# A change to a kernel

A Trainium2 kernel in raw Bass. Each change is traced through the code before it is run; then its result is given, and at the end why.

## The inputs

From the reference program:

~~~python
D_MODEL = 1024
BATCH = 1
SEQ = 512
DEPTH = 1
SSM_HEADDIM = 64
SSM_HEADS = 16
SSM_INNER = SSM_HEADS * SSM_HEADDIM
SSM_GROUPS = 2
SSM_HPG = SSM_HEADS // SSM_GROUPS
SSM_STATE = 64
CONV_K = 4
CHUNK = 128
CONV_DIM = SSM_INNER + 2 * SSM_GROUPS * SSM_STATE
ATT_HEADS = 8
ATT_HEADDIM = 128
ATT_INNER = ATT_HEADS * ATT_HEADDIM
Q_BLOCK = 128
N_BRANCHES = 2
EPS = 1e-6
IN_SPLITS = (SSM_INNER, CONV_DIM, SSM_HEADS, ATT_INNER, ATT_INNER, ATT_INNER, ATT_INNER, ATT_HEADS, N_BRANCHES * D_MODEL)
IN_COLS = int(sum(IN_SPLITS))
DEPTH_2 = 2
N_A = DEPTH_2 // 2
N_B = DEPTH_2 - N_A
N_HEADS = 16
HEAD_DIM = D_MODEL // N_HEADS
CONV_W = 31
FFN_DIM = 2816
FFN_CONV_W = 3
PLE_DIM = 256
LN_EPS = 1e-5
DN_ALPHA = (2.0 * DEPTH_2) ** 0.25
DN_BETA = (8.0 * DEPTH_2) ** -0.25
_drawn_inputs = setup_inputs
def setup_inputs(seed=0):
    out = dict(first_inputs(seed))
    for name, value in second_inputs(seed + 1).items():
        if name != "x":
            out[name + "_2"] = value
    return out
def setup_inputs(seed=0):
    import zlib
    import numpy as np
    out = dict(_drawn_inputs(seed))
    spreads = {}
    factors = {'b_ada': 8.0,
     'norm_w': 4.372,
     'conv_b': 25.32,
     'd_skip': 200.0,
     'ssm_norm_w': 6.897,
     'b_gate': 29.973,
     'a_pw1_b_2': 8.0,
     'a_dw_b_2': 6.556,
     'a_ln_g_2': 75.281,
     'a_ln_b_2': 70.806,
     'a_pw2_b_2': 24.338,
     'ffn_conv_b_2': 8.0}
    for name, (base, spread) in spreads.items():
        noise = np.random.default_rng([zlib.crc32(name.encode()), seed]).standard_normal(out[name].shape)
        drawn = base * np.exp(spread * noise) if base else spread * noise
        out[name] = __import__('jax').numpy.asarray(drawn.astype(out[name].dtype))
    for name, factor in factors.items():
        out[name] = (out[name] * factor).astype(out[name].dtype)
    return out
~~~

## The kernel

This version passes the check below. Parts that the changes do not touch are left out, as marked.

~~~python
from contextlib import ExitStack
import numpy as np
import concourse.bass as bass
from concourse import mybir
F32 = mybir.dt.float32
F32R = mybir.dt.float32r
BF16 = mybir.dt.bfloat16
ACT = mybir.ActivationFunctionType
ALU = mybir.AluOpType
AX_X = mybir.AxisListType.X
P = 128
D = 1024
T = 512
KC = D // P
NT = T // P
SSM_HEADS, SSM_P, SSM_N, SSM_GROUPS = 16, 64, 64, 2
SSM_INNER = SSM_HEADS * SSM_P
HPG = SSM_HEADS // SSM_GROUPS
# ... lines 19 to 22 left out
SB_HEADS, SB_DIM = 16, 64
# ... lines 24 to 29 left out
PLE = 256
PC = PLE // P
# ... lines 32 to 46 left out
STAGES = [("xbc", XBC_C // 2), ("q", 4), ("z", 4), ("k", 4), ("ssm_out", 8), ("v", 4), ("za", 4), ("att_out", 8),
          ("w_out", 4), ("pw1", 8), ("pw2", 4), ("gate0", 4), ("up0", FC), ("down0", 4 * DOWN_S),
          ("q1", 4), ("k1", 4), ("v1", 4), ("wo", 4), ("gate1", 4), ("up1", FC), ("down1", 4 * DOWN_S)]
SLOT0, GROUP0 = {}, {}
# ... lines 51 to 56 left out
COUNT = dict(STAGES)
# ... lines 58 to 66 left out
class Step:
    def __init__(self, first, turn=0):
        self.first, self.turn = first, turn
    def val(self, mul=1, add=0):
        return mul * self.first + add + 2 * mul * self.turn
    def half(self, mul=1, add=0):
# ... lines 73 to 75 left out
class Chain:
    def __init__(self, eng, sem):
        self.eng, self.sem, self.base, self.k = eng, sem, 0, 0
    def did(self, ins):
        ins.then_inc(self.sem, 1)
        self.k += 1
    def settle(self, but=0):
        self.eng.wait_ge(self.sem, self.base + self.k - but)
def steps(eng, chain, n, per, body, head=0, tail=0):
# ... lines 85 to 94 left out
    if turns > 0:
        with eng.Fori(0, turns) as t:
            for i in range(2):
                one(Step(head + i, t))
# ... lines 99 to 102 left out
def build(nc, w, w_ada, w_small, w_ple, p_t, x_t, par, out):
    with ExitStack() as ctx:
        KB = 1024
        base = (nc.sbuf_base + 31) // 32 * 32
        def at(name, kb, shape, dt=F32):
            return nc.alloc_sbuf_tensor_at(name, shape, dt, offset=base + int(kb * KB))
        def sem(name):
            return ctx.enter_context(nc.semaphore(name))
        X = at("X", 0, [P, KC, T])
        H = at("H", 16, [P, KC, T], F32R)
        L = at("L", 32, [P, KC, T], F32R)
# ... lines 114 to 116 left out
        A = 96
        TT = at("TT", 188, [P, 4, T])
        CS = at("CS", 196, [P, T])
        MISC = 198
        ADA = [at(f"ADA{k}", (A + 12 * k) if k < 6 else (16, 32)[k - 6], [P, 3 * D]) for k in range(KC)]
        ADAS = at("ADAS", A + 72, [P, 3 * D])
# ... lines 123 to 125 left out
        XD = at("XD", A + 36, [P, NT, SSM_INNER])
        XDD = at("XDD", A + 52, [P, NT, SSM_INNER])
        ST = at("ST", A + 68, [P, 3, T])
        SELE = at("SELE", A + 68, [P, HPG, P], F32R)
        BTOK = at("BTOK", A + 74, [P, NT, P])
        CBM = at("CBM", A + 76, [P, 2, T])
        MT = at("MT", A + 80, [P, 2, T])
        SM = at("SM", A + 84, [P, 4, T])
        ZS = at("ZS", A + 36, [P, KC, T])
        YHS = at("YHS", A + 36, [P, KC, T], F32R)
        YH = at("YH", A + 68, [P, KC, T], F32R)
        YL = at("YL", A + 20, [P, KC, T], F32R)
# ... lines 138 to 154 stand in the diff
        CVB = at("CVB", A + 60, [P, 1, T])
        DW = at("DW", A + 62, [P, 2, PE_TAPS * KC], F32R)
        DWC = at("DWC", A + 66, [P, 2, 2, PE_TAPS])
        HCH = at("HCH", A + 68, [P, 2, PAD + T], F32R)
        HCL = at("HCL", A + 73, [P, 2, PAD + T], F32R)
        FH = at("FH", A + 0, [P, FC, T], F32R)
        FL = at("FL", A + 44, [P, FC, T], F32R)
        PPL = at("PPL", A + 88, [P, PC, T], F32R)
        PWR = at("PWR", A + 36, [P, PC, D])
# ... lines 164 to 170 stand in the diff
        o = int(o * 32 + 1) / 32
        def small(name, shape, dt=F32):
            nonlocal o
            t = at(name, o, shape, dt)
            n = int(np.prod(shape[1:])) * (2 if dt == BF16 else 4)
            o += (n + 31) // 32 * 32 / KB
            return t
        IDENT = small("IDENT", [P, P])
# ... lines 179 to 184 left out
        GX = small("GX", [P, KC])
        CSIL = small("CSIL", [P, KC])
# ... lines 187 to 199 left out
        PS = ctx.enter_context(nc.psum_tensor("PS", [P, 8, T], F32))
# ... lines 201 to 209 left out
        par_in, x_in, sw_in, c_ready = sem("par_in"), sem("x_in"), sem("sw_in"), sem("c_ready")
        ada_in = [sem(f"ada_in{k}") for k in range(KC)]
        const_ready = sem("const_ready")
        act_own, dve_own, pool_own = sem("act_own"), sem("dve_own"), sem("pool_own")
        raw_in = [sem("raw_in0"), sem("raw_in1")]
        w_hi, w_lo = sem("w_hi"), sem("w_lo")
        slot_done = sem("slot_done")
        bank_free = sem("bank_free")
        sw_hi, sw_lo = sem("sw_hi"), sem("sw_lo")
        ada_sum, ada_ps, ada_ready = sem("ada_sum"), sem("ada_ps"), sem("ada_ready")
        sq_ready, sq_used, std_ready = sem("sq_ready"), sem("sq_used"), sem("std_ready")
        t_ready, hi_ready, h_ready = sem("t_ready"), sem("hi_ready"), sem("h_ready")
        sum_ready, mean_ready, cen_ready = sem("sum_ready"), sem("mean_ready"), sem("cen_ready")
        xc_ready = sem("xc_ready")
        dt_ps, dt_u, dt_e, dt_w, dt_l, dt_x, dt_d, dt_rows = (sem(s) for s in (
            "dt_ps", "dt_u", "dt_e", "dt_w", "dt_l", "dt_x", "dt_d", "dt_rows"))
        tok_ps, tok_ready, bt_ps, bt_ready, cb_ps, cb_ready = (sem(s) for s in (
            "tok_ps", "tok_ready", "bt_ps", "bt_ready", "cb_ps", "cb_ready"))
        xt_ps, xt_used, e_ps, e_exp, ce_ready, st_ps, st_ready = (sem(s) for s in (
            "xt_ps", "xt_used", "e_ps", "e_exp", "ce_ready", "st_ps", "st_ready"))
        seg_ps, seg_ready, seg_exp, mt_ready, y_ps, y_used = (sem(s) for s in (
            "seg_ps", "seg_ready", "seg_exp", "mt_ready", "y_ps", "y_used"))
        zs_ready, yz_ready = sem("zs_ready"), sem("yz_ready")
        sig_ready = sem("sig_ready")
        lg_ready, nm_ready, p_exp, pn_ready, tr_ready, pt_ready, pv_done, ot_ready = (sem(s) for s in (
            "lg_ready", "nm_ready", "p_exp", "pn_ready", "tr_ready", "pt_ready", "pv_done", "ot_ready"))
        za_ready, ya_ready, ya_hi, ya_lo = (sem(s) for s in ("za_ready", "ya_ready", "ya_hi", "ya_lo"))
        mg_ready, mg_hi, mg_lo = sem("mg_ready"), sem("mg_hi"), sem("mg_lo")
        hc_hi, hc_lo, dw_hi, dwc_ready, dg_ready, cp_ps = (sem(s) for s in (
            "hc_hi", "hc_lo", "dw_hi", "dwc_ready", "dg_ready", "cp_ps"))
        sele_ready = sem("sele_ready")
        cs_ready, csx_hi, csx_lo = sem("cs_ready"), sem("csx_hi"), sem("csx_lo")
        ple_in, ple_hi, ple_lo, pg_ready, pg_used = (sem(s) for s in (
            "ple_in", "ple_hi", "ple_lo", "pg_ready", "pg_used"))
        gc_ready, sl_ready, ff_hi, ff_lo = (sem(s) for s in ("gc_ready", "sl_ready", "ff_hi", "ff_lo"))
# ... lines 245 to 252 stand in the diff
        LN_OF = {N_CONV: 0, N_MIX0: 1, N_OUT0: 2, N_MIX1: 3, N_OUT1: 4}
        SIG0, _n = {}, 0
        for s in ("ssm_out", "att_out", "pw1", "gate0", "gate1"):
            SIG0[s] = _n
            _n += COUNT[s]
        K_PART = [range(0), range(0, 4), range(4, 8), range(0)]
        GATE_LAG = 3
        def ple_bank(layer, j):
            return 2 * ((GROUP0[f"gate{layer}"] + 1) % 2) if j % 2 else 6
        SB_OFF = {0: 0, 1: T, 3: T + 3 * P, 2: 2 * T}
        SB_PARTS = (slice(T, SBC), slice(0, T))
        block = ctx.enter_context(nc.Block())
        @block.gpsimd
        def _(pool):
# ... lines 267 to 274 left out
            for c, v in ((MEANC, 1.0 / D), (ONEC, 1.0), (NEGC, -1.0), (EPS_LN, LN_EPS), (EPS_RMS, RMS_EPS)):
                own.did(nc.gpsimd.memset(c, v))
            own.did(nc.gpsimd.memset(SGN[0:32], 1.0))
            own.settle()
            own.did(nc.gpsimd.memset(SGN[32:64], -1.0))
            own.settle()
# ... lines 281 to 290 left out
            def diagonals(s):
                p = s.odd()
                pool.wait_ge(dwc_ready, s.val(1, 1))
                for part in range(2):
                    for k in range(PE_TAPS):
                        ins = nc.gpsimd.tensor_scalar(DG[:, p, part, k, :], IDENT[:], DWC[:, p, part, k:k + 1], None,
                                                      ALU.mult)
                ins.then_inc(dg_ready, 1)
# ... lines 299 to 321 left out
        def _(pe):
# ... lines 323 to 327 left out
            def slot(s, stage, units, ready=None, last=True, mul=1, part=0, ks=KC, group=None):
# ... lines 329 to 332 left out
                if part == 0 and not (isinstance(s.val(), int) and s.val(1, GROUP0[stage]) < 2):
                    pe.wait_ge(bank_free, s.val(1, GROUP0[stage] - 1))
# ... lines 335 to 342 left out
            def gemm(stage, units, ready=None):
                def one(s):
                    first = isinstance(s.val(), int) and s.val() == 0
                    slot(s, stage, units, ready if first else None)
                steps(pe, None, COUNT[stage], 0, one, head=2 if stage == "xbc" else 1 if ready else 0)
            def slot_step(i, stage, units):
                j, k = divmod(i, KC)
                p, b = (SLOT0[stage] + j) % 2, (GROUP0[stage] + j) % 2
                if k == 0:
                    pe.wait_ge(w_lo, SLOT0[stage] + j + 1)
                    pe.wait_ge(bank_free, GROUP0[stage] + j - 1)
# ... lines 354 to 359 left out
            hl, ylh = (H, L), (YH, YL)
            def normed(n):
                return h_ready, lambda k: KC * n + k + 1
            def token_major(stage):
                def one(s):
# ... lines 365 to 367 left out
                    for k in range(KC):
                        wh, wl = WH[:, p, k::KC, :], WL[:, p, k::KC, :]
                        for c in range(NT):
                            cc = slice(c * P, (c + 1) * P)
                            ps = PS[:, 2 * b + c // 2, (c % 2) * 2 * P:(c % 2 + 1) * 2 * P]
                            nc.tensor.matmul(ps, H[:, k, cc], wh, start=k == 0 and c % 2 == 0, stop=False,
                                             skip_group_check=True)
                            nc.tensor.matmul(ps, H[:, k, cc], wl, start=False, stop=False, skip_group_check=True)
                            mm = nc.tensor.matmul(ps, L[:, k, cc], wh, start=False, stop=k == KC - 1,
                                                  skip_group_check=True)
# ... lines 378 to 401 left out
            def xt(i):
                c, half = divmod(i, 2)
# ... lines 404 to 429 left out
            for g in range(SSM_GROUPS):
                r = slice(g * SSM_N, (g + 1) * SSM_N)
                for c in range(NT):
                    cc = slice(c * P, (c + 1) * P)
# ... lines 434 to 460 left out
            def y(h):
# ... lines 462 to 469 left out
                for c in range(NT):
                    cc = slice(c * P, (c + 1) * P)
# ... lines 472 to 474 left out
                    if c:
                        mm = nc.tensor.matmul(ps, ST[g * 64:g * 64 + 64, c - 1, r * 64:r * 64 + 64],
                                              CE[g * 64:g * 64 + 64, r, cc], start=False, stop=True,
                                              skip_group_check=True)
# ... lines 479 to 492 left out
            def logits(i):
                h, qb = divmod(i, NT)
                n = (qb + 1) * P
                if i < 2:
                    pe.wait_ge(bank_free, GROUP0["v"] + COUNT["v"])
# ... lines 498 to 501 left out
                nc.tensor.matmul(ps[:, 0:n], QK[:, h, qb * P:n], QK[:, KC + h, 0:n], start=False, stop=False,
                                 skip_group_check=True)
                nc.tensor.matmul(ps[:, 0:n], SEL[:, 32 + h:33 + h].to_broadcast([P, P]), CSX[:, 0:n], start=False,
                                 stop=True, skip_group_check=True).then_inc(lg_ready, 1)
# ... lines 506 to 541 left out
            def pw1(s):
                first = isinstance(s.val(), int) and s.val() == 0
# ... lines 544 to 551 left out
            def feed_forward(layer, n_mix, n_out):
                gate = f"gate{layer}"
                def ple(j):
                    if j >= 2:
                        pe.wait_ge(pg_used, KC // 2 * layer + j - 1)
                    for u in range(2):
                        m = 2 * j + u
                        for k in range(PC):
                            mm = product(PS[:, ple_bank(layer, j) + u, :], WPH[:, k, m * P:(m + 1) * P],
                                         WPL[:, k, m * P:(m + 1) * P], PPH[:, k, :], PPL[:, k, :], k == 0, k == PC - 1)
# ... lines 562 to 568 left out
                for j in range(COUNT[gate]):
# ... lines 570 to 572 left out
                gemm(f"up{layer}", (hl, hl))
# ... lines 574 to 583 left out
            gemm("q1", (hl, hl), normed(N_OUT0))
            gemm("k1", (hl, hl))
            token_major("v1")
            def zs(h):
                pb, c = (h % 2) * 64, h // 2
                r = slice(pb, pb + 64)
                if h == 0:
                    pe.wait_ge(bank_free, GROUP0["v1"] + COUNT["v1"])
                if h >= 2:
                    pe.wait_ge(a_ready, h - 1)
                flat = PS[:, 4 * (h % 2):4 * (h % 2) + 3, :].rearrange("p b t -> p (b t)")
# ... lines 595 to 602 stand in the diff
                if h == 0:
                    pe.wait_ge(tri_ready, 1)
                flat = PS[:, 4 * (h % 2):4 * (h % 2) + 3, :].rearrange("p b t -> p (b t)")
                for ex, ready in ((EXH[h % 2], sp_hi), (EXL[h % 2], sp_lo)):
                    pe.wait_ge(ready, 2 * h + 1)
                    for kc in (1, 2, 3, 0):
                        if kc == 0:
                            pe.wait_ge(ready, 2 * h + 2)
                        for jc in range(kc, NT):
                            o = SB_OFF[kc] + (jc - kc) * P
                            w = T - jc * P
                            lhs = TRIR[:, 0:P] if kc == jc else TRIR[:, P:P + 1].to_broadcast([P, P])
                            mm = nc.tensor.matmul(flat[:, o:o + w], lhs, ex[:, SB_OFF[jc]:SB_OFF[jc] + w],
                                                  start=False, stop=True, skip_group_check=True)
                mm.then_inc(tri_done, 1)
            def sb_values(h):
# ... lines 619 to 628 stand in the diff
                if i < SB_HEADS:
                    zs(i)
                if 1 <= i <= SB_HEADS:
# ... lines 632 to 638 stand in the diff
            own = Chain(act, act_own)
            a = nc.scalar.activation
            tables = nc.scalar.preload_act_table_set
            def split_hi(s, mul, g):
                if isinstance(s.val(), int) and s.val(mul, g) >= NSLOTS:
                    return
                p = s.odd(mul, g)
                act.wait_ge(raw_in[p], 16 * s.half(mul, g) + 16)
                if not (isinstance(s.val(), int) and s.val(mul, g) < 2):
                    act.wait_ge(slot_done, s.val(mul, g - 1))
                a(WH[:, p], RAW[:, p], ACT.Copy).then_inc(w_hi, 1)
            def slots(stage, body, per=0, tail=0, head=0):
                g0 = SLOT0[stage]
                def one(s):
                    split_hi(s, 1, g0 + 1)
                    body(s, s.odd(1, GROUP0[stage]))
                steps(act, own, COUNT[stage], per, one, tail=tail, head=head)
            def evacuated(s, stage):
                act.wait_ge(slot_done, s.val(1, SLOT0[stage] + 1))
            def squares(n, src, ready=None):
# ... lines 659 to 666 left out
                a(TT[:, 2, :], NB, ACT.Sqrt, bias=EPS_LN if n in LN_OF else EPS_RMS).then_inc(std_ready, 1)
            def norm_hi(n, dst, hi, bias=None, func=ACT.Identity, ms=range(KC)):
                for m in ms:
                    act.wait_ge(t_ready, KC * n + m + 1)
                    if bias is None:
                        a(hi[:, m, :], dst[:, m, :], ACT.Copy).then_inc(hi_ready, 1)
                    else:
                        a(hi[:, m, :], dst[:, m, :], func, bias=bias(m))
                        a(dst[:, m, :], dst[:, m, :], func, bias=bias(m)).then_inc(hi_ready, 1)
# ... lines 676 to 679 left out
            a(AEXP[0:SSM_HEADS], PAR[0:SSM_HEADS, PCOL["a_log"]:PCOL["a_log"] + 1], ACT.Exp).then_inc(c_ready, 1)
            act.wait_ge(sw_in, 16)
            a(SWH[:], SWR[:], ACT.Copy).then_inc(sw_hi, 1)
# ... lines 683 to 687 left out
            for m in range(KC):
                act.wait_ge(t_ready, m + 1)
                a(H[:, m, :], XN[:, m, :], ACT.Identity, bias=ADAV[:, m:m + 1], scale=GX[:, m:m + 1])
                a(XN[:, m, :], XN[:, m, :], ACT.Identity, bias=ADAV[:, m:m + 1],
                  scale=GX[:, m:m + 1]).then_inc(hi_ready, 1)
            def xbc(s, p):
                if s.first == COUNT["xbc"] - 1:
                    split_hi(Step(0), 1, SLOT0["q"] + 1)
                act.wait_ge(bank_free, s.val(1, GROUP0["xbc"] + 1))
# ... lines 697 to 701 left out
            a(SM[0:SMALL, 1, :], SM[0:SMALL, 1, :], ACT.Exp).then_inc(dt_e, 1)
            act.wait_ge(dt_w, 1)
            a(SM[0:SMALL, 3, :], SM[0:SMALL, 2, :], ACT.Ln).then_inc(dt_l, 1)
            act.wait_ge(bt_ps, 1)
            a(BTOK[:].rearrange("p c n -> p (c n)"), PS[:, 4, :], ACT.Copy).then_inc(bt_ready, 1)
            act.wait_ge(cs_ready, 1)
            a(CSX[0:64], CS[0:64], ACT.Copy).then_inc(csx_hi, 1)
            act.wait_ge(dt_x, 1)
            a(SM[0:SSM_HEADS, 1, :], SM[0:SSM_HEADS, 1, :], ACT.Exp).then_inc(dt_d, 1)
            act.wait_ge(cb_ps, 2)
            for g in range(SSM_GROUPS):
                a(CBM[:, g, :], PS[:, 4 + g, :], ACT.Copy).then_inc(cb_ready, 1)
            for r in range(HPG):
                act.wait_ge(e_ps, r + 1)
                a(EL[:, r, :], PS[:, 6 + r % 2, P - 1::P], ACT.Exp)
                a(CE[:, r, :], PS[:, 6 + r % 2, :], ACT.Exp).then_inc(e_exp, 1)
            def copy(stage, dst, m0, scale):
                def body(s, p):
                    evacuated(s, stage)
                    act.wait_ge(bank_free, s.val(1, GROUP0[stage]))
                    a(rows(dst, s.val(2, m0), 2), PS[:, 2 * p:2 * p + 2, :], ACT.Copy,
                      scale=scale).then_inc(bank_free, 1)
                return body
# ... lines 725 to 729 left out
            for h in range(SSM_HEADS):
# ... lines 731 to 735 left out
                a(MT[:, h % 2, :], MT[:, h % 2, :], ACT.Exp).then_inc(seg_exp, 1)
            def z(s, p):
                evacuated(s, "z")
                act.wait_ge(bank_free, s.val(1, GROUP0["z"]))
# ... lines 740 to 744 left out
            def gates(stage, bias0, name):
                def body(s, p):
                    evacuated(s, stage)
                    a(TT[:, p, :], PS[:, 2 * p + 1, :], ACT.Sigmoid,
                      bias=dcol(name, s.val(1, bias0))).then_inc(sig_ready, 1)
# ... lines 750 to 769 left out
            def p_turned(i):
# ... lines 771 to 774 left out
                a(PT[:, 0:qb + 1, qb * P:(qb + 1) * P],
                  PS[:, 6, 0:(qb + 1) * P].rearrange("p (k q) -> p k q", q=P), ACT.Copy).then_inc(pt_ready, 1)
            n = NT * FOX_HEADS
            def za(j):
                act.wait_ge(slot_done, SLOT0["za"] + j + 1)
                act.wait_ge(bank_free, GROUP0["za"] + j)
                b = (GROUP0["za"] + j) % 2
                a(ZA[:, 2 * j:2 * j + 2, :], PS[:, 2 * b:2 * b + 2, :], ACT.Silu).then_inc(bank_free, 1)
            def gated_hi(m):
                act.wait_ge(ya_ready, m + 1)
                a(YH[:, m, :], QK[:, m, :], ACT.Copy).then_inc(ya_hi, 1)
# ... lines 786 to 807 left out
            def att_out(s, p):
                gates("att_out", KC, "b_gate")(s, p)
                act.wait_ge(mg_ready, s.val(1, 1))
                a(rows(MH, s.val(), 1), rows(P1, s.val(), 1), ACT.Copy).then_inc(mg_hi, 1)
            slots("att_out", att_out)
            slots("w_out", lambda s, p: None)
            act.wait_ge(bank_free, GROUP0["w_out"] + COUNT["w_out"])
# ... lines 815 to 819 left out
            def split_ple_hi(layer):
                act.wait_ge(ple_in, 32 * (layer + 1))
                a(WPH[:], PWR[:], ACT.Copy)
                a(PPH[:], PR[:], ACT.Copy).then_inc(ple_hi, 1)
            tables("sigmoid_and_others")
            a(DW[:, 0, :], col("dw_w", 0, PE_TAPS * KC), ACT.Copy).then_inc(dw_hi, 1)
            def pw1(s, p):
                gates("pw1", KC, "pw1_b")(s, p)
                act.wait_ge(bank_free, s.val(1, GROUP0["pw1"] + 1))
                q = s.odd()
                a(HCH[:, q:q + 1, :], rows(HC, s.val(), 1), ACT.Copy).then_inc(hc_hi, 1)
# ... lines 831 to 835 left out
            norm_hi(N_CONV, CV, YH, lambda m: col("ln_b", m), ACT.Silu)
            split_ple_hi(0)
            slots("pw2", lambda s, p: None)
            def feed_forward(layer, n_mix, n_out):
                def ple(j):
                    act.wait_ge(pg_ready, KC // 2 * layer + j + 1)
                    b = ple_bank(layer, j)
                    a(PO[:, 2 * j:2 * j + 2, :], PS[:, b:b + 2, :], ACT.Copy).then_inc(pg_used, 1)
# ... lines 844 to 851 left out
                def gate_body(s, p):
                    evacuated(s, gate)
                    act.wait_ge(bank_free, s.val(1, GROUP0[gate]))
                    a(TT[:, 0:2, :], PS[:, 2 * p:2 * p + 2, :], ACT.Sigmoid).then_inc(sig_ready, 1)
                tables("sigmoid_and_others")
                slots(gate, gate_body)
                up = f"up{layer}"
                def up_body(s, p):
                    act.wait_ge(gc_ready, s.val(1, FC * layer + 1))
                    a(TT[:, p, :], TT[:, 3, :], ACT.Silu).then_inc(sl_ready, 1)
                    act.wait_ge(bank_free, s.val(1, GROUP0[up] + 1))
                    a(rows(FH, s.val(), 1), TT[:, 3:4, :], ACT.Copy).then_inc(ff_hi, 1)
                tables("silu_and_others")
                slots(up, up_body)
                down = f"down{layer}"
                def down_one(s):
                    for part in range(DOWN_S):
                        split_hi(s, DOWN_S, SLOT0[down] + part + 1)
                steps(act, own, 4, 0, down_one, tail=2 if layer else 0)
# ... lines 871 to 906 stand in the diff
            for m in range(KC):
                act.wait_ge(t_ready, KC * N_OUT1 + m + 1)
                a(X[:, m, :], X[:, m, :], ACT.Identity, bias=col("out_b", KC + m)).then_inc(out_ready, 1)
        @block.vector
        def _(dve):
            own = Chain(dve, dve_own)
            v = nc.vector
            acc, tmp = TT[:, 2, :], TT[:, 3, :]
            def split_lo(s, mul, g):
# ... lines 916 to 919 left out
                v.tensor_tensor(WL[:, p], RAW[:, p], WH[:, p].bitcast(F32), ALU.subtract).then_inc(w_lo, 1)
            def slots(stage, body, per=0, tail=0, head=0):
                g0 = SLOT0[stage]
                def one(s):
                    split_lo(s, 1, g0 + 1)
                    body(s, s.odd(1, GROUP0[stage]))
                steps(dve, own, COUNT[stage], per, one, tail=tail, head=head)
            def evacuated(s, stage, mul=1, more=0):
                dve.wait_ge(slot_done, s.val(mul, SLOT0[stage] + 1 + more))
            def free(s, stage, ins):
                ins.then_inc(bank_free, 1)
            def earlier_free(s, stage):
                dve.wait_ge(bank_free, s.val(1, GROUP0[stage]))
            def norm_out(n, src, dst, g, hi=None, lo=None, ms=range(KC)):
                if 0 in ms:
                    dve.wait_ge(std_ready, n + 1)
                    own.did(v.reciprocal(acc, acc))
                    own.settle()
                def low(m):
                    dve.wait_ge(hi_ready, KC * n + m + 1)
                    v.tensor_tensor(lo[:, m, :], dst[:, m, :], hi[:, m, :].bitcast(F32),
                                    ALU.subtract).then_inc(h_ready, 1)
# ... lines 942 to 948 left out
            def center(n, src):
                dve.wait_ge(mean_ready, LN_OF[n] + 1)
                for m in range(KC):
                    v.tensor_tensor(src[:, m, :], src[:, m, :], MB, ALU.subtract).then_inc(cen_ready, 1)
# ... lines 953 to 958 left out
            v.tensor_tensor(SWL[:], SWR[:], SWH[:].bitcast(F32), ALU.subtract).then_inc(sw_lo, 1)
            for k in range(KC):
# ... lines 961 to 972 left out
                for part in ADA_PARTS if k == KC - 1 else (0,):
                    cc = slice(part * D, (part + 1) * D) if k == KC - 1 else slice(0, 3 * D)
                    ins = v.scalar_tensor_tensor(ADAS[:, cc], ADA[k][:, cc], CSIL[:, k:k + 1], ADAS[:, cc], ALU.mult,
                                                 ALU.add)
                    if k == KC - 1:
                        ins.then_inc(ada_sum, 1)
# ... lines 979 to 981 left out
            def modulation(part):
                cc = slice(part * KC, (part + 1) * KC)
# ... lines 984 to 992 left out
            for m in range(KC):
                dve.wait_ge(hi_ready, m + 1)
                v.tensor_tensor(L[:, m, :], XN[:, m, :], H[:, m, :].bitcast(F32), ALU.subtract).then_inc(h_ready, 1)
# ... lines 996 to 998 left out
            for g in range(SSM_GROUPS):
                ins = v.tensor_copy(SELE[:, :, g * 64:g * 64 + 64], sel[:, g, :].unsqueeze(2).to_broadcast([P, HPG, 64]))
            ins.then_inc(sele_ready, 1)
            def xbc(s, p):
                evacuated(s, "xbc")
                for tap in range(CONV_K):
                    d = tap
                    for u in range(2):
# ... lines 1007 to 1012 left out
                        else:
                            ins = v.scalar_tensor_tensor(dst[:, :, d:T], ps[:, :, 0:T - d], w_, dst[:, :, d:T],
# ... lines 1015 to 1052 left out
            for c in range(NT):
                cc = slice(c * P, (c + 1) * P)
# ... lines 1055 to 1071 left out
            for i in range(2 * NT):
                c, half = divmod(i, 2)
                dve.wait_ge(xt_ps, i + 1)
                ps = PS[:, 6 + i % 2, :].rearrange("p (h d) -> p h d", d=SSM_P)
                hs = slice(half * 8, half * 8 + 8)
# ... lines 1077 to 1080 left out
                ins = scaled(XD, 1)
                if c < NT - 1:
                    own.did(ins)
                    ins = scaled(XDD, 2)
# ... lines 1085 to 1188 left out
            def att_out(s, p):
                earlier_free(s, "att_out")
                dve.wait_ge(sig_ready, s.val(1, SIG0["att_out"] + 1))
                ins = v.tensor_tensor(TT[:, p:p + 1, :], PS[:, 2 * p:2 * p + 1, :], TT[:, p:p + 1, :], ALU.mult)
# ... lines 1193 to 1200 left out
            def w_out(s, p):
                evacuated(s, "w_out")
                for u in range(2):
# ... lines 1204 to 1206 left out
                    ins = v.scalar_tensor_tensor(x, PS[:, 2 * p + u:2 * p + u + 1, :], g, x, ALU.mult, ALU.add)
# ... lines 1208 to 1224 left out
            def pw1(s, p):
# ... lines 1226 to 1236 left out
                for n, k in enumerate(range(PE_TAPS, DW_K)):
# ... lines 1238 to 1246 left out
                    if n == 2:
                        dve.wait_ge(hc_hi, s.val(1, 1))
                        v.tensor_tensor(HCL[:, q:q + 1, :], hc, HCH[:, q:q + 1, :].bitcast(F32),
                                        ALU.subtract).then_inc(hc_lo, 1)
# ... lines 1251 to 1269 left out
            def split_ple_lo(layer):
                dve.wait_ge(ple_hi, layer + 1)
                own.did(v.tensor_tensor(WPL[:], PWR[:], WPH[:].bitcast(F32), ALU.subtract))
                v.tensor_tensor(PPL[:], PR[:], PPH[:].bitcast(F32), ALU.subtract).then_inc(ple_lo, 1)
# ... lines 1274 to 1281 left out
            def added(stage, mul=1, more=0, first=1.0):
                def body(s, p):
# ... lines 1284 to 1286 left out
                    if first == 1.0:
                        ins = v.tensor_tensor(x, x, ps, ALU.add)
                    else:
                        ins = v.scalar_tensor_tensor(x, x, first, ps, ALU.mult, ALU.add)
                    free(s, stage, ins)
                    dve.wait_ge(bank_free, s.val(1, GROUP0[stage] + 1))
# ... lines 1293 to 1299 left out
            def feed_forward(layer, n_mix, n_out, g_out):
# ... lines 1301 to 1303 left out
                def gate_body(s, p):
                    dve.wait_ge(sig_ready, s.val(1, SIG0[gate] + 1))
                    dve.wait_ge(pg_used, s.val(1, COUNT[gate] * layer + 1))
# ... lines 1307 to 1309 left out
                    free(s, gate, v.scalar_tensor_tensor(x, x, ALPHA, TT[:, 0:2, :], ALU.mult, ALU.add))
                slots(gate, gate_body, per=1)
                up = f"up{layer}"
                def up_body(s, p):
                    evacuated(s, up)
# ... lines 1315 to 1318 left out
                    for d in range(FCONV_K):
                        w_ = dcol("fconv_w", s.val(1, (layer * FCONV_K + FCONV_K - 1 - d) * FC))
                        if d == 0:
                            own.did(v.tensor_scalar(c, gate_ps, w_, dcol("fconv_b", s.val(1, layer * FC)), ALU.mult,
                                                    ALU.add))
                            own.settle()
                        else:
                            ins = v.scalar_tensor_tensor(c[:, :, d:T], gate_ps[:, :, 0:T - d], w_, c[:, :, d:T],
                                                         ALU.mult, ALU.add)
                            if d == FCONV_K - 1:
                                ins.then_inc(gc_ready, 1)
                            else:
                                own.did(ins)
                                own.settle()
                    dve.wait_ge(sl_ready, s.val(1, FC * layer + 1))
                    free(s, up, v.tensor_tensor(c, TT[:, p:p + 1, :], PS[:, 2 * p:2 * p + 1, :], ALU.mult))
                    dve.wait_ge(ff_hi, s.val(1, FC * layer + 1))
                    v.tensor_tensor(rows(FL, s.val(), 1), c, rows(FH, s.val(), 1).bitcast(F32),
                                    ALU.subtract).then_inc(ff_lo, 1)
                slots(up, up_body, per=FCONV_K - 1, head=1)
                own.did(v.memset(acc, 0.0))
                down = f"down{layer}"
                def down_one(s):
                    for part in range(DOWN_S):
                        split_lo(s, DOWN_S, SLOT0[down] + part + 1)
                    added(down, DOWN_S, DOWN_S - 1)(s, s.odd(1, GROUP0[down]))
                steps(dve, own, 4, 2, down_one, tail=2 if layer else 0)
                ln_front(n_out)
                if layer == 0:
                    norm_out(n_out, X, X, g_out, H, L)
# ... lines 1349 to 1364 stand in the diff
                                        ALU.subtract).then_inc(sp_lo, 1)
# ... lines 1366 to 1376 stand in the diff
                if s.first == 2:
                    split_ple_lo(1)
                else:
                    own.did(v.memset(STAT[:, 0, 0:1], 0.0))
            slots("wo", wo, per=3, head=COUNT["wo"])
            feed_forward(1, N_MIX1, N_OUT1, lambda m: col("out_g", KC + m))
def _unit(w, m, k0=0):
# ... lines 1384 to 1387 left out
def _slots(i):
# ... lines 1389 to 1391 left out
    both = lambda a, b: [(_unit(a, j), _unit(b, j)) for j in range(a.shape[1] // P)]
# ... lines 1393 to 1395 left out
    parts = [pairs(cut(XBC0, XBC)), pairs(cut(Q0, D)), pairs(cut(Z0, D)), pairs(cut(K0, D)),
             both(i["w_proj_ssm"], cut(G0, D)), pairs(cut(V0, D)), pairs(cut(ZA0, D)), both(i["w_proj_att"], cut(G0 + D, D)),
             pairs(i["w_out"]), both(pw1[:, 0:D], pw1[:, D:2 * D]), pairs(i["a_pw2_w_2"][0])]
# ... lines 1399 to 1446 left out
~~~

## The check

Each version is built for the chip and then run in the instruction-level simulator with its race detector on. The run must end, and the outputs must be finite and agree with the reference within bounds. A version can fail by a data race, a semaphore race, a deadlock, NaN or inf, wrong values, a read of memory that it has not written, or a refusal by the build. The simulator fills memory that was never written with NaN and refuses most reads of bytes that still belong to an earlier tile.

## Change 1, to the kernel above

~~~diff
--- before.py
+++ after.py
@@ -138,17 +138,21 @@
         P1 = at("P1", A + 0, [P, KC, T])
         QK = at("QK", A + 52, [P, 2 * KC, T])
         VTOK_F = at("VTOK_F", A + 20, [P, NT, D])
-        VTOK = at("VTOK", A + 0, [P, NT, D])
         YLA = at("YLA", A + 52, [P, KC, T], F32R)
         PT = at("PT", A + 84, [P, NT, T])
         ZA = at("ZA", A + 36, [P, KC, T])
         MH = at("MH", A + 36, [P, KC, T], F32R)
         ML = at("ML", A + 20, [P, KC, T], F32R)
         SBC = sum(T - P * k for k in range(NT))
-        EX = [at(f"EX{i}", A + 36 + 5 * i, [P, SBC]) for i in range(2)]
-        EXH = [at(f"EXH{i}", A + 16 + 5 * i, [P, SBC], F32R) for i in range(2)]
-        EXL = [at(f"EXL{i}", A + 26 + 5 * i, [P, SBC], F32R) for i in range(2)]
-        AT = [at("AT0", A + 46, [P, SBC]), at("AT1", A + 84, [P, SBC])]
+        KS = at("KS", A + 0, [P, SB_HEADS, T], F32R)
+        QHH = at("QHH", A + 32, [P, SB_HEADS, T], F32R)
+        QL = at("QL", A + 64, [P, KC, T], F32R)
+        VTOK = at("VTOK", A + 80, [P, NT, D])
+        SYH = at("SYH", A + 0, [P, KC, T], F32R)
+        SYL = at("SYL", A + 64, [P, KC, T], F32R)
+        EX = [at(f"EX{i}", o, [P, SBC]) for i, o in enumerate((16, 21, 192))]
+        EXH = [at(f"EXH{i}", 26 + 5 * i, [P, SBC], F32R) for i in range(2)]
+        EXL = [at(f"EXL{i}", 36 + 5 * i, [P, SBC], F32R) for i in range(2)]
         HC = at("HC", A + 0, [P, KC, PAD + T])
         CV = at("CV", A + 20, [P, KC, T])
         DG = at("DG", A + 36, [P, 2, 2, PE_TAPS, P], F32R)
@@ -164,7 +168,7 @@
         WPH = at("WPH", A + 44, [P, PC, D], F32R)
         WPL = at("WPL", A + 52, [P, PC, D], F32R)
         PR = at("PR", A + 60, [P, PC, T])
-        PPH = at("PPH", A + 64, [P, PC, T], F32R)
+        PPH = at("PPH", A + 84, [P, PC, T], F32R)
         PO = at("PO", A + 0, [P, KC, T])
         PAR = at("PAR", MISC, [P, NPAR])
         o = MISC + NPAR * 4 / KB
@@ -245,8 +249,9 @@
         tri_ready = sem("tri_ready")
         sz_ps, sz_exp, sp_ready, sp_hi, sp_lo = (sem(s) for s in (
             "sz_ps", "sz_exp", "sp_ready", "sp_hi", "sp_lo"))
-        tri_done, a_ready, sb_pv, so_ready = (sem(s) for s in ("tri_done", "a_ready", "sb_pv", "so_ready"))
+        tri_done, a_ready, sb_pv = (sem(s) for s in ("tri_done", "a_ready", "sb_pv"))
         so_hi, so_lo = sem("so_hi"), sem("so_lo")
+        qk_hi = sem("qk_hi")
         out_ready, out_done = sem("out_ready"), sem("out_done")
         ADA_PARTS = (1, 0, 2)
         N_X, N_SSM, N_FINAL, N_CONV, N_MIX0, N_OUT0, N_MIX1, N_OUT1 = range(8)
@@ -595,8 +600,11 @@
                 for kc in (0, 1, 3, 2):
                     w = T - kc * P
                     reg = flat[:, SB_OFF[kc]:SB_OFF[kc] + w]
-                    nc.tensor.matmul(reg, QK[r, KC + c, kc * P:(kc + 1) * P], QK[r, c, kc * P:T], start=kc != 3,
-                                     stop=True, skip_group_check=True)
+                    kk = slice(kc * P, (kc + 1) * P)
+                    nc.tensor.matmul(reg, KS[:, h, kk], QHH[:, h, kc * P:T], start=kc != 3, stop=True,
+                                     skip_group_check=True)
+                    nc.tensor.matmul(reg, KS[r, h, kk], QL[r, c, kc * P:T], start=False, stop=True,
+                                     skip_group_check=True)
                     mm = nc.tensor.matmul(reg[:, 0:P], IDB[:], M_SB[:], start=False, stop=True, skip_group_check=True)
                 mm.then_inc(sz_ps, 1)
             def tri(h):
@@ -619,10 +627,10 @@
                 pb = (h % 2) * 64
                 pe.wait_ge(a_ready, h + 1)
                 if h >= 2:
-                    pe.wait_ge(so_ready, h - 1)
+                    pe.wait_ge(so_lo, h - 1)
                 for kc in range(NT):
                     mm = nc.tensor.matmul(PS[pb:pb + 64, 4 * (h % 2) + 3, kc * P:T], VTOK[:, kc, h * 64:h * 64 + 64],
-                                          AT[h % 2][:, SB_OFF[kc]:SB_OFF[kc] + T - kc * P], start=kc == 0,
+                                          EX[h % 3][:, SB_OFF[kc]:SB_OFF[kc] + T - kc * P], start=kc == 0,
                                           stop=True, skip_group_check=True)
                 mm.then_inc(sb_pv, 1)
             for i in range(SB_HEADS + 2):
@@ -632,7 +640,7 @@
                     tri(i - 1)
                 if i >= 2:
                     sb_values(i - 2)
-            gemm("wo", (ylh, ylh), (so_lo, lambda k: k + 1))
+            gemm("wo", ((SYH, SYL), (SYH, SYL)), (so_lo, lambda k: max(2 * k + 2, SB_HEADS - 1)))
             feed_forward(1, N_MIX1, N_OUT1)
         @block.scalar
         def _(act):
@@ -871,36 +879,48 @@
                 squares(n_out, X, (cen_ready, KC * LN_OF[n_out]))
             feed_forward(0, N_MIX0, N_OUT0)
             norm_hi(N_OUT0, X, H, lambda m: col("out_b", m))
-            slots("q1", copy("q1", QK, 0, float(SB_DIM ** -0.5)))
-            slots("k1", copy("k1", QK, KC, 1.0))
+            def q1_hi(s, p):
+                evacuated(s, "q1")
+                for u in range(2):
+                    for half in range(2):
+                        ins = a(QHH[64 * half:64 * half + 64, 4 * s.first + u:4 * s.first + 4:2, :],
+                                PS[64 * u:64 * u + 64, 2 * p:2 * p + 2, :], ACT.Copy, scale=float(SB_DIM ** -0.5))
+                ins.then_inc(qk_hi, 1)
+            def k1_hi(s, p):
+                evacuated(s, "k1")
+                for u in range(2):
+                    ins = a(KS[64 * u:64 * u + 64, 4 * s.first + u:4 * s.first + 4:2, :],
+                            PS[64 * u:64 * u + 64, 2 * p:2 * p + 2, :], ACT.Copy)
+                ins.then_inc(qk_hi, 1)
+            slots("q1", q1_hi, head=COUNT["q1"])
+            slots("k1", k1_hi, head=COUNT["k1"])
+            act.wait_ge(bank_free, GROUP0["v1"])
             slots("v1", v_copy("v1", VTOK))
             tables("natural_log_exp_and_others")
             def weights(h):
                 flat = PS[:, 4 * (h % 2):4 * (h % 2) + 3, :].rearrange("p b t -> p (b t)")[:, 0:SBC]
                 act.wait_ge(tri_done, h + 1)
-                if h >= 2:
-                    act.wait_ge(sb_pv, h - 1)
-                a(AT[h % 2][:], flat, ACT.Exp).then_inc(a_ready, 1)
-            for i in range(SB_HEADS):
-                ex = EX[i % 2]
-                flat = PS[:, 4 * (i % 2):4 * (i % 2) + 3, :].rearrange("p b t -> p (b t)")[:, 0:SBC]
-                act.wait_ge(sz_ps, i + 1)
-                own.did(a(ex[:], flat, ACT.Abs))
-                own.settle()
-                own.did(a(ex[:], ex[:], ACT.Exp, scale=-1.0))
-                if i:
+                a(EX[h % 3][:], flat, ACT.Exp).then_inc(a_ready, 1)
+            def sb_out_hi(h):
+                pb = (h % 2) * 64
+                act.wait_ge(sb_pv, h + 1)
+                a(SYH[pb:pb + 64, h // 2, :], PS[pb:pb + 64, 4 * (h % 2) + 3, :], ACT.Copy).then_inc(so_hi, 1)
+            for i in range(SB_HEADS + 2):
+                if i < SB_HEADS:
+                    ex = EX[i % 3]
+                    flat = PS[:, 4 * (i % 2):4 * (i % 2) + 3, :].rearrange("p b t -> p (b t)")[:, 0:SBC]
+                    act.wait_ge(sz_ps, i + 1)
+                    if i >= 3:
+                        act.wait_ge(sb_pv, i - 2)
+                    own.did(a(ex[:], flat, ACT.Exp))
+                    own.settle()
+                    for cc in SB_PARTS:
+                        a(ex[:, cc], ex[:, cc], ACT.Ln, bias=1.0).then_inc(sz_exp, 1)
+                if 1 <= i <= SB_HEADS:
                     weights(i - 1)
-                own.settle()
-                for cc in SB_PARTS:
-                    a(ex[:, cc], ex[:, cc], ACT.Ln, bias=1.0).then_inc(sz_exp, 1)
-                for n, cc in enumerate(SB_PARTS):
-                    act.wait_ge(sp_ready, 2 * i + n + 1)
-                    a(EXH[i % 2][:, cc], ex[:, cc], ACT.Copy).then_inc(sp_hi, 1)
-            weights(SB_HEADS - 1)
-            act.wait_ge(so_ready, SB_HEADS)
-            for m in range(KC):
-                a(YH[:, m, :], QK[:, m, :], ACT.Copy).then_inc(so_hi, 1)
-            act.wait_ge(so_lo, KC)
+                if i >= 2:
+                    sb_out_hi(i - 2)
+            act.wait_ge(so_lo, SB_HEADS)
             load_ple(1)
             slots("wo", lambda s, p: s.first == 2 and split_ple_hi(1), head=COUNT["wo"])
             feed_forward(1, N_MIX1, N_OUT1)
@@ -1349,16 +1369,38 @@
                 else:
                     norm_out(n_out, X, X, g_out)
             feed_forward(0, N_MIX0, N_OUT0, lambda m: col("out_g", m))
-            for s_ in ("q1", "k1", "v1"):
-                slots(s_, lambda s, p: None)
+            def q1_lo(s, p):
+                dve.wait_ge(qk_hi, s.first + 1)
+                for u in range(2):
+                    r = slice(64 * u, 64 * u + 64)
+                    ins = v.scalar_tensor_tensor(QL[r, 2 * s.first:2 * s.first + 2, :], PS[r, 2 * p:2 * p + 2, :],
+                                                 float(SB_DIM ** -0.5),
+                                                 QHH[r, 4 * s.first + u:4 * s.first + 4:2, :].bitcast(F32),
+                                                 ALU.mult, ALU.subtract)
+                free(s, "q1", ins)
+            def k1_lo(s, p):
+                dve.wait_ge(qk_hi, COUNT["q1"] + s.first + 1)
+                for u in range(2):
+                    r, other = slice(64 * u, 64 * u + 64), slice(64 - 64 * u, 128 - 64 * u)
+                    hs = slice(4 * s.first + u, 4 * s.first + 4, 2)
+                    ins = v.tensor_tensor(KS[other, hs, :], PS[r, 2 * p:2 * p + 2, :], KS[r, hs, :].bitcast(F32),
+                                          ALU.subtract)
+                free(s, "k1", ins)
+            slots("q1", q1_lo, head=COUNT["q1"])
+            slots("k1", k1_lo, head=COUNT["k1"])
+            slots("v1", lambda s, p: None)
             for i in range(SB_HEADS + 2):
-                flat = PS[:, 4 * (i % 2):4 * (i % 2) + 3, :].rearrange("p b t -> p (b t)")[:, 0:SBC]
-                ex = EX[i % 2]
                 if i < SB_HEADS:
+                    flat = PS[:, 4 * (i % 2):4 * (i % 2) + 3, :].rearrange("p b t -> p (b t)")[:, 0:SBC]
+                    ex = EX[i % 3]
+                    if i >= 2:
+                        dve.wait_ge(tri_done, i - 1)
                     for n, cc in enumerate(SB_PARTS):
                         dve.wait_ge(sz_exp, 2 * i + n + 1)
-                        v.scalar_tensor_tensor(ex[:, cc], flat[:, cc], 0.0, ex[:, cc], ALU.max,
-                                               ALU.add).then_inc(sp_ready, 1)
+                        v.scalar_tensor_tensor(ex[:, cc], ex[:, cc], 20.0, flat[:, cc], ALU.min,
+                                               ALU.max).then_inc(sp_ready, 1)
+                        dve.wait_ge(sp_ready, 2 * i + n + 1)
+                        v.tensor_copy(EXH[i % 2][:, cc], ex[:, cc]).then_inc(sp_hi, 1)
                     for n, cc in enumerate(SB_PARTS):
                         dve.wait_ge(sp_hi, 2 * i + n + 1)
                         v.tensor_tensor(EXL[i % 2][:, cc], ex[:, cc], EXH[i % 2][:, cc].bitcast(F32),
@@ -1366,11 +1408,9 @@
                 if i >= 2:
                     h = i - 2
                     pb = (h % 2) * 64
-                    dve.wait_ge(sb_pv, h + 1)
-                    v.tensor_copy(QK[pb:pb + 64, h // 2, :], PS[pb:pb + 64, 4 * (h % 2) + 3, :]).then_inc(so_ready, 1)
-            for m in range(KC):
-                dve.wait_ge(so_hi, m + 1)
-                v.tensor_tensor(YL[:, m, :], QK[:, m, :], YH[:, m, :].bitcast(F32), ALU.subtract).then_inc(so_lo, 1)
+                    dve.wait_ge(so_hi, h + 1)
+                    v.tensor_tensor(SYL[pb:pb + 64, h // 2, :], PS[pb:pb + 64, 4 * (h % 2) + 3, :],
+                                    SYH[pb:pb + 64, h // 2, :].bitcast(F32), ALU.subtract).then_inc(so_lo, 1)
             own.did(v.memset(acc, 0.0))
             def wo(s, p):
                 added("wo", first=ALPHA)(s, p)
~~~

### Trace

1. The hunks in order.
   - Tensors: AT goes; VTOK moves to A+80. New are KS (A+0), QHH (A+32), QL (A+64), SYH (A+0) and SYL (A+64). EX becomes three buffers at 16, 21 and 192; EXH moves to 26 and 31, EXL to 36 and 41.
   - PPH moves from A+64 to A+84.
   - Semaphores: `so_ready` goes, `qk_hi` arrives.
   - PE: `zs` takes two products per region; `sb_values` reads `EX[h % 3]` and waits on `so_lo`; `wo` reads SYH/SYL.
   - ACT: q1/k1 write high parts, softplus becomes Exp then Ln, and `sb_out_hi` is added.
   - DVE: q1/k1 low parts with `free`, min/max, the EXH copy, and SYL.

2. Byte map (KB), A = 96. SBC = 512+384+256+128 = 1280, so 5 KB each.
   - KS 96..128, QHH 128..160, QL 160..176, VTOK 176..192.
   - TT is 188..196, so VTOK covers TT rows 0 and 1. EX2 at 192..197 covers TT rows 2 and 3 and half of CS.
   - EX0, EX1, EXH and EXL fill 16..46, inside H and L.
   - SYH lies on KS heads 0..7, SYL on QL.
   Every overlap needs an order. The comprehension's `o` is its own scope, so `small`'s `nonlocal o` is unaffected.

3. Are H and L dead when EX0 is written? ACT's first Exp follows `act.wait_ge(sz_ps, i + 1)`. PE raises that at the end of `zs(0)`, after every v1 matmul. The Trainium skill's TensorE page says matmuls start and complete in program order, so H and L have been read. EXH and EXL come later still. Closed.

4. q1 indices, j = 1, u = 1: `4*s.first+u:4*s.first+4:2` gives heads 5 and 7; PS rows 64..127 of the two banks are chunks 2 and 3, whose odd heads are 5 and 7. Both halves of QHH receive them. QL takes rows r of chunks 2 and 3, being scaled PS minus QHH on the same rows. For j = 3 the heads are 12..15, so QHH is complete. k1: the high part sits in the head's own half, and the low part goes to `other`. `KS[:, h]` with QHH is therefore (Khi+Klo)·Qhi, and `KS[r, h]` with `QL[r, c]` adds Khi·Qlo. The sum is the wanted product.

5. Legality of these operands. DVE takes one PSUM input and one SBUF input, both starting at r; the two-SBUF-input quadrant trouble does not arise. Outputs start at 0 or 64. In `k1_lo`, u = 0 writes rows 64..127 of even heads while u = 1 reads those rows of odd heads: disjoint. KS, QHH and QL are all F32R, written under that dtype before the matmuls.

6. Are the old bytes under KS, QHH and QL released? FH and FL (96..184) were read by down0. ACT writes after `evacuated(s, "q1")`, a slot_done that PE reaches after down0; DVE writes after `qk_hi`, which follows it. Only the last ACT instruction carries the increment, but ScalarE is strict FIFO, so the earlier writes are covered. VTOK's part over FL and PPL is later still, and TT 0/1 last served the N_OUT0 norm, whose output q1 consumed.

7. bank_free: can two engines' increments be confused? q1 and k1 are now freed by DVE alone, after down0's DVE frees. ACT's v1 frees come after `act.wait_ge(bank_free, GROUP0["v1"])`, which needs all k1 frees. PE's `zs(0)` waits for all v1 frees, so it also sees KS and QL. Each group still increments once. The head=COUNT calls keep `s.first` an integer, 0..3.

8. PSUM in `zs`: kc 0 is bank 0; kc 1 and 3 share bank 1 (512..1024); kc 2 is bank 2. kc 1 starts the bank, and kc 3's first product finds its bits clear and overwrites; QL and the mask then add. That agrees with the skill's has_written rule.

9. The pipeline by hand.
   - i = 0: ACT Exp, settle, Ln, sz_exp 1, 2. DVE max, copies, sp_hi 1, 2, then sp_lo.
   - i = 1: PE runs zs(1), tri(0), giving tri_done 1; ACT runs Exp(1), Ln(1), weights(0), a_ready 1.
   - i = 2: PE zs(2) needs a_ready 1; tri(1); sb_values(0), sb_pv 1. DVE waits tri_done 1 before reusing EXH0 and EXL0. ACT runs weights(1), then sb_out_hi(0).
   - i = 3: ACT reuses EX0 after sb_pv 1, and sb_values(0) preceded zs(3) on PE.
   - i = 4: sb_values(2) waits so_lo 1, from DVE's trip 2.
   - i = 17: sb_values(15), sb_out_hi(15), so_lo 16.
   No wait points forward.

10. Does the first sp_hi let PE write a bank DVE still reads? SB_PARTS' first part is 512..1280, banks 1 and 2. tri begins with kc 1, 2, 3 there and waits for the second part before kc 0. DVE's second part reads bank 0 only. Disjoint banks.

11. weights(h) rewrites EX[h%3], which DVE read for EXL. sp_lo follows that read, PE waits for sp_lo, and tri_done follows. Closed. SYL in rows r of chunk h//2 overwrites exactly the QL of heads h, already used by zs(h). SYH chunk h//2 covers KS head h//2, at most h, also used.

12. Values: a masked z gives Exp 0, Ln(1) = 0, max(0, z) = 0. For z above 20 the min gives 20 and the max gives z. Overflow would need z above 88; inputs are normalised and scaled by 1/8, though the exact spread is not printed.

13. wo: `max(2 * k + 2, 15)` gives 15 for k 0..6 and 16 for k 7. Chunk 6 needs 14, chunk 7 needs 16. The first group uses banks inside 0..3; bank 3's last reader is head 14, so_lo 15. Banks 4..7 belong to the next group, after 16. DVE's `memset(acc)` over EX2 follows so_hi 16, hence sb_pv 16.

14. PLE: load_ple(1) follows so_lo 16, so QHH under PWR and PR is dead. PPH at 180..184 and PPL at 184..188 cover VTOK, also dead, and avoid SYL (160..176). In layer 0 PPH lies beyond YH (164..180); FL rows 20 and 21 come in up0, after `pg_used`. Some tensor lines are left out, but none printed is live there.

15. No fault survives. The riskiest access is ACT's reuse of `EX[i % 3]` while PE may read it, closed by `act.wait_ge(sb_pv, i - 2)`; beside it stands DVE's EXH reuse, closed by `dve.wait_ge(tri_done, i - 1)`. The forecast is a pass, with the remaining doubt in omitted lines.

Verdict before the run: it passes the check (chance of passing: 80 in 100).

### Result

The version passed the check. It also gave the right result on a Trainium2 chip.

## Why change 1 passed

A near version failed with a data race:

~~~text
PsumBankConflict: PSUM bank conflict (core 0): Activation READ(PS) and the earlier PE WRITE(PS) both use PSUM bank 3, partitions 0-31, and nothing orders them: the earlier instruction is PE instruction #6893 and engine Activation is only synchronized with PE instructions through #6877.
Prior Instruction I-5537 :  PE Matmult out=[dt.float32@PS_set+1536:[[4096, 128], [1, 512]]] in=[dt.float32r@SYH_93_set+512:[[4096, 128], [1, 512]], dt.float32r@WL_54_set+3200:[[4096, 128], [1, 128]]] start_tensor_calc=False stop_tensor_calc=False tile_size=(128, 128) tile_position=(0, 0) 
[cut]
~~~

From that version to this one:

~~~diff
--- before.py
+++ after.py
@@ -641,5 +641,5 @@
                 if i >= 2:
                     sb_values(i - 2)
-            gemm("wo", ((SYH, SYL), (SYH, SYL)), (so_lo, lambda k: 2 * k + 2))
+            gemm("wo", ((SYH, SYL), (SYH, SYL)), (so_lo, lambda k: max(2 * k + 2, SB_HEADS - 1)))
             feed_forward(1, N_MIX1, N_OUT1)
         @block.scalar
~~~

The easiest place to break is the handover of PSUM bank 3 at the end. `sb_out_hi` reads bank `4 * (h % 2) + 3`, so even heads use bank 3; head 14 is the last.

When PE leaves `sb_values(15)` it has only waited for `so_lo` 14, heads 0 to 13. The `wo` products follow, into bank pairs inside 0..3. With `2 * k + 2` the first trips wait for 2 and 4, already met, so PE may write bank 3 while head 14 is still to be read.

The near run says so: PE #6893 writes `PS_set+1536`, bank 3, with `SYH_93_set+512`, chunk 1, and an unordered Activation READ touches the same bank. The message does not name the reader's head, but head 14 is the only one left: the `so_lo` 14 that PE has passed covers every earlier even head.

Now `max(2 * k + 2, SB_HEADS - 1)` makes the first product wait for 15. `so_lo` 15 comes from DVE's read of head 14, which itself waits `so_hi` 15, so both reads are finished. Head 15 reads bank 7, and chunk 7 still waits for 16.

The deciding rule is in the message and the Trainium skill's PSUM page: two engines on one bank and quadrant must be ordered, whatever the addresses. Data readiness of chunk k is a different condition.

The trace in hindsight. The forecast was right. Step 13 decided it: the wait is 15 for k 0..6, 16 for k 7, and bank 3's last reader is head 14.

One false clause there: "Banks 4..7 belong to the next group". The printed bodies use `2 * p` and `2 * p + 1` with p 0 or 1, so the next `wo` group takes the other pair inside 0..3.

Step 15 named EX reuse as the riskiest access; the near run points to bank 3.

Step 4's sum leaves out Klo·Qlo, so it is the wanted product only up to that small term, which the bounds allow. Step 12 rested on an unprinted spread; the result settles that the outputs for these inputs are finite and within bounds. Step 14 leaned on left-out tensor lines, and the result leaves no conflict the checker saw.

To carry over. When a product's wait is written per input chunk, check separately that its output bank is free: find the last reader of that bank on each engine and the semaphore count that covers it before the first write.
